# A change to a kernel

A Trainium2 kernel in Tile. Each change is traced through the code before it is run; then its result is given, and at the end why.

## The inputs

From the reference program:

~~~python
D_MODEL = 1024
BATCH = 1
SEQ = 4096
DEPTH = 1
CTX_LEN = 256
GRID_W = 64
D_HGRN = 512
HGRN_HEADS = 4
HGRN_HEAD_DIM = D_HGRN // HGRN_HEADS
HGRN_CHUNK = 64
D_CONV = 512
CONV_WIDTH = 31
D_MIX = D_HGRN + D_CONV
SPLITS = [D_HGRN, 2 * D_HGRN, 3 * D_HGRN, 4 * D_HGRN, 5 * D_HGRN,
          5 * D_HGRN + D_CONV, 5 * D_HGRN + 2 * D_CONV]
D_IN = 5 * D_HGRN + 3 * D_CONV
EPS = 1e-6
kernel_name = "hymba_hgrn2_conformer_dit_block"
_first_inputs = setup_inputs
_narrow_inputs = setup_inputs
_drawn_inputs = setup_inputs
def setup_inputs(seed: int = 0) -> dict:
    key = jax.random.key(seed)
    ks = jax.random.split(key, 20)
    nrm = jax.random.normal
    f32 = jnp.float32
    return {
        "x": nrm(ks[0], (BATCH, SEQ, D_MODEL), f32),
        "c": nrm(ks[1], (BATCH, D_MODEL), f32),
        "ctx": nrm(ks[2], (BATCH, CTX_LEN, D_MODEL), f32),
        "c_ctx": nrm(ks[3], (D_MODEL,), f32),
        "norm_g": 1.0 + 0.02 * nrm(ks[4], (DEPTH, D_MODEL), f32),
        "w_mod": 0.5 * D_MODEL ** -0.5 * nrm(ks[5], (DEPTH, D_MODEL, 3 * D_MODEL), f32),
        "b_mod": 0.02 * nrm(ks[6], (DEPTH, 3 * D_MODEL), f32),
        "w_in": D_MODEL ** -0.5 * nrm(ks[7], (DEPTH, D_MODEL, D_IN), f32),
        "lb_logits": 0.5 * nrm(ks[8], (DEPTH + 1, 2, D_HGRN), f32),
        "hgrn_norm_g": 1.0 + 0.02 * nrm(ks[9], (DEPTH, D_HGRN), f32),
        "conv_w": CONV_WIDTH ** -0.5 * nrm(ks[10], (DEPTH, CONV_WIDTH, D_CONV), f32),
        "conv_b": 0.02 * nrm(ks[11], (DEPTH, D_CONV), f32),
        "conv_ln_g": 1.0 + 0.02 * nrm(ks[12], (DEPTH, D_CONV), f32),
        "conv_ln_b": 0.02 * nrm(ks[13], (DEPTH, D_CONV), f32),
        "w_out": D_MIX ** -0.5 * nrm(ks[14], (DEPTH, D_MIX, D_MODEL), f32),
        "final_norm_g": 1.0 + 0.02 * nrm(ks[15], (D_MODEL,), f32),
    }
def setup_inputs(seed=0):
    import zlib
    import numpy as np
    out = dict(_first_inputs(seed))
    spreads = {}
    factors = {'ctx': 8.0,
     'c_ctx': 8.0,
     'norm_g': 8.0,
     'b_mod': 3.95,
     'hgrn_norm_g': 28.505,
     'conv_b': 24.531,
     'conv_ln_g': 40.192,
     'conv_ln_b': 39.072,
     'final_norm_g': 8.283}
    for name, (base, spread) in spreads.items():
        noise = np.random.default_rng([zlib.crc32(name.encode()), seed]).standard_normal(out[name].shape)
        drawn = base * np.exp(spread * noise) if base else spread * noise
        out[name] = __import__('jax').numpy.asarray(drawn.astype(out[name].dtype))
    for name, factor in factors.items():
        out[name] = (out[name] * factor).astype(out[name].dtype)
    return out
def setup_inputs(seed=0):
    out = dict(_narrow_inputs(seed))
    wider = {'hgrn_norm_g': 4.59, 'conv_ln_g': 4.67, 'conv_ln_b': 4.64, 'final_norm_g': 3.25}
    for name, times in wider.items():
        mean = out[name].mean()
        out[name] = (mean + times * (out[name] - mean)).astype(out[name].dtype)
    return out
def setup_inputs(seed=0):
    import zlib
    import numpy as np
    out = dict(_drawn_inputs(seed))
    spreads = {}
    factors = {}
    for name, (base, spread) in spreads.items():
        noise = np.random.default_rng([zlib.crc32(name.encode()), seed]).standard_normal(out[name].shape)
        drawn = base * np.exp(spread * noise) if base else spread * noise
        out[name] = __import__('jax').numpy.asarray(drawn.astype(out[name].dtype))
    for name, factor in factors.items():
        out[name] = (out[name] * factor).astype(out[name].dtype)
    return out
~~~

## The kernel

This version passes the check below. Parts that the changes do not touch are left out, as marked.

~~~python
from contextlib import ExitStack
import concourse.bass as bass
from concourse import mybir
from concourse._compat import with_exitstack
from concourse.masks import make_identity
F16 = mybir.dt.float16
BF16 = mybir.dt.bfloat16
F32 = mybir.dt.float32
F32R = mybir.dt.float32r
I32 = mybir.dt.int32
U8 = mybir.dt.uint8
AF = mybir.ActivationFunctionType
ALU = mybir.AluOpType
AX = mybir.AxisListType
PSUM = bass.MemoryType.PSUM
DRAM = bass.MemoryType.DRAM
P = 128
D = 1024
KC = D // P
T = 4096
TB = 256
NB = T // TB
CTX = 256
NH = 4
GW = 64
TAPS = 31
HALF = TAPS // 2
H = P // 2
# ... lines 29 to 31 left out
G_Q, G_ZF, G_ZB, G_V, G_GA, G_U, G_UG, G_GB = range(8)
R_C, R_CC = 0, 8
R_NG, R_BM, R_LB, R_HG, R_CB, R_LG, R_LBI = 0, 8, 32, 48, 52, 56, 60
NROW = 64
def merge(*gens):
    runs = []
    for n, g in gens:
        runs.append([0, n, g])
    while runs:
        r = min(runs, key=lambda r: r[0] / r[1])
        try:
            next(r[2])
            r[0] += 1
        except StopIteration:
            runs.remove(r)
def chain(*gs):
    for g in gs:
        yield from g
def part(g, n):
    for _ in range(n):
        next(g)
        yield
def idle(n):
    for _ in range(n):
        yield
# ... lines 57 to 63 left out
    for _ in range(3):
# ... lines 65 to 72 left out
def fap(t, off, dims):
    return bass.AP(t.tensor, t.offset + off, [list(t.ap[0])] + [list(d) for d in dims])
# ... lines 75 to 78 left out
):
# ... lines 80 to 83 left out
    sm = ctx.enter_context(tc.tile_pool(name="sm", bufs=2))
    dr = ctx.enter_context(tc.tile_pool(name="dr", bufs=1, space=DRAM))
    ps_pr = ctx.enter_context(tc.tile_pool(name="ps_pr", bufs=2, space=PSUM))
    ps_tr = ctx.enter_context(tc.tile_pool(name="ps_tr", bufs=2, space=PSUM))
    ps_lv = ctx.enter_context(tc.tile_pool(name="ps_lv", bufs=2, space=PSUM))
    ps_o = ctx.enter_context(tc.tile_pool(name="ps_o", bufs=2, space=PSUM))
# ... lines 90 to 97 left out
    s_b = const([P, NH, P], name="s_b")
    fb_all = const([P, T // P, NH], name="fb_all")
    lbv = const([P, 2, NH], name="lbv")
    oml = const([P, 2, NH], name="oml")
# ... lines 102 to 104 left out
    es = const([P, 2, 8], name="es")
    aTd = [dr.tile([P, 2, KC, TB], F16, tag=f"aTd{b}", name=f"aTd{b}") for b in range(NB)]
    opd = [dr.tile([P, NH * P], F32, tag=f"opd{g}", name=f"opd{g}") for g in range(T // P)]
    qbd = [dr.tile([P, NH * P], F32, tag=f"qbd{g}", name=f"qbd{g}") for g in range(T // P)]
# ... lines 109 to 138 left out
    def split_chunk(hi, lo, st, g, dve=False):
# ... lines 140 to 147 left out
    wp = ctx.enter_context(tc.tile_pool(name="wp", bufs=1))
    e1 = ctx.enter_context(tc.tile_pool(name="e1", bufs=1))
    with ExitStack() as s1:
        W = {g: wp.tile([P, 2, KC, 512], F16, tag=f"w{g}", name=f"w{g}") for g in (G_ZF, G_V, G_U, G_UG)}
        pair = wp.tile([P, 2, 2, KC, 512], F16, tag="pair", name="pair")
        W[G_ZB], W[G_Q] = pair[:, 0], pair[:, 1]
        m1 = s1.enter_context(tc.tile_pool(name="m1", bufs=1))
        marks = {"sig": []}
        def after(ins):
            return tc.issue_after(ins.ins)
        def prep(src, r0, which, aT, spread=False):
            xt, ssq = [], sm.tile([P, 2], F32, tag="xssq", name="xssq")
            for i in range(2):
                t = e1.tile([P, D], F32, tag="xt", name="xt", bufs=2)
                nc.sync.dma_start(t, src[r0 + i * P : r0 + (i + 1) * P, :])
                xt.append(t)
            for i in range(2):
                junk = e1.tile([P, D], BF16, tag="A", name="junk")
                nc.scalar.activation(junk, xt[i], AF.Square, accum_out=ssq[:, i : i + 1])
            yield
            r = sm.tile([P, 2], F32, tag="xr", name="xr")
            nc.vector.tensor_scalar(ssq, ssq, 1.0 / D, EPS, ALU.mult, ALU.add)
            rsqrt(nc, sm, r, ssq, 2, "xr")
            for i in range(2):
                nc.vector.tensor_scalar(xt[i], xt[i], r[:, i : i + 1], None, ALU.mult)
# ... lines 173 to 179 stand in the diff
                    if spread and hf:
                        ps = ps_o.tile([P, 2, TB], F32, tag="o", name="ps_x")
                    else:
                        ps = ps_tr.tile([P, 2, TB], F32, tag="tr", name="ps_x")
                    for kk in range(2):
                        k = hf * 4 + k2 * 2 + kk
                        for i in range(2):
                            nc.tensor.transpose(ps[:, kk, i * P : (i + 1) * P], xt[i][:, k * P : (k + 1) * P], ident)
                    for kk in range(2):
                        k = hf * 4 + k2 * 2 + kk
                        nc.scalar.activation(A[:, k2 * 2 + kk, :], ps[:, kk, :], AF.Identity,
                                             scale=gv[:, which, k : k + 1], bias=shv[:, which, k : k + 1])
                    yield
                sl = slice(hf * 4, hf * 4 + 4)
                nc.vector.tensor_copy(aT[:, 0, sl, :], A)
                marks["aT"] = nc.vector.tensor_tensor(aT[:, 1, sl, :], A, aT[:, 0, sl, :], ALU.subtract)
                yield
        N_PREP = 8
        def prep_rows(r0, aT):
            for i in range(2):
                t = e1.tile([P, D], F32, tag="xt", name="xt", bufs=2)
                hl = e1.tile([P, 2, D], F16, tag="A", name="hl")
                nc.sync.dma_start(t, x[r0 + i * P : r0 + (i + 1) * P, :])
                yield
                ssq = sm.tile([P, 1], F32, tag="xssq", name="xssq")
                nc.scalar.activation(hl[:, 0, :].bitcast(BF16), t, AF.Square, accum_out=ssq)
                nc.vector.tensor_scalar(ssq, ssq, 1.0 / D, EPS, ALU.mult, ALU.add)
                r = sm.tile([P, 1], F32, tag="xr", name="xr")
                rsqrt(nc, sm, r, ssq, 1, "xq")
                yield
                for sl in (slice(0, 512), slice(512, D)):
                    ts = t[:, sl]
                    nc.vector.scalar_tensor_tensor(ts, ts, r, gs[:, 0, sl], ALU.mult, ALU.mult)
                    yield
                    nc.vector.tensor_tensor(ts, ts, gs[:, 1, sl], ALU.add)
                    nc.scalar.copy(hl[:, 0, sl], ts)
                    yield
                    nc.vector.tensor_tensor(hl[:, 1, sl], ts, hl[:, 0, sl], ALU.subtract)
                    yield
                for j in range(2):
                    nc.sync.dma_start_transpose(aT[:, j, :, i * P : (i + 1) * P], hl[:, j, :])
        N_ROWS = 16
        def new_aT(b):
            return e1.tile([P, 2, KC, TB], F16, tag=f"aT{b % 2}", name="aT")
        def proj_cm(ps, w, aT, ct):
            for j in range(2):
                n = 0
                for wi, ai in PASSES:
                    for k in range(KC):
                        nc.tensor.matmul(ps[:, j, :], w[:, wi, k, (ct + j) * P : (ct + j + 1) * P], aT[:, ai, k, :],
                                         start=n == 0, stop=n == 23)
                        n += 1
                if j == 0:
                    yield
        def proj_v(which, aT, vt, i):
            pv = ps_pr.tile([P, 512], F32, tag="pr", name="pv")
            n = 0
            for wi, ai in PASSES:
                for k in range(KC):
                    nc.tensor.matmul(pv, aT[:, ai, k, i * P : (i + 1) * P], W[G_V][:, wi, k, :], start=n == 0, stop=n == 23)
                    n += 1
                    if n == 12:
# ... lines 242 to 274 stand in the diff
                n = t.shape[1]
                nc.sync.dma_start(t, win_rows(g, k, n))
                k += n
        def halves(t, n=4):
            return [t[:, i : i + n, :] for i in range(0, t.shape[1], n)]
        def scale_w(g, parts, gate=None):
            ssq = sm.tile([P, 8], F32, tag="ssq", name="ssq")
            k = 0
            for i, t in enumerate(parts):
                n = t.shape[1]
                nc.scalar.activation(W[g].bitcast(BF16)[:, 0, k : k + n, :], t, AF.Square, accum_out=ssq[:, i : i + 1])
# ... lines 286 to 291 left out
        def split_w(g, parts):
            k = 0
            for t in parts:
                n = t.shape[1]
                split_chunk(W[g][:, 0, k : k + n, :], W[g][:, 1, k : k + n, :], t, g, dve=k % 4 == 2)
                k += n
                yield
        sc32 = m1.tile([P, KC, 32], F32, tag="SD", name="sc32")
# ... lines 300 to 306 stand in the diff
            nc.sync.dma_start(cols[r0 : r0 + 8, :], src.rearrange("(r p) -> r p", p=P))
        MOD = (2, 3, 0, 1)
        for r0, src in ((R_NG, norm_g[0]), (R_BM, b_mod[0]), (R_LB, lb_logits.rearrange("a b n -> (a b n)")),
                        (R_HG, hgrn_norm_g[0]), (R_CB, conv_b[0]), (R_LG, conv_ln_g[0]), (R_LBI, conv_ln_b[0])):
# ... lines 311 to 317 stand in the diff
                                  w_mod[i * P : (i + n) * P, 512 * j : 512 * j + 512].rearrange("(k p) n -> p k n", p=P))
        load_mod(2, 4)
        aTc = new_aT(-1)
        prep_ctx = prep(cx, 0, 1, aTc, spread=True)
        next(prep_ctx)
        load_mod(3, 4)
        raws = {G_ZF: halves(raw(G_V), 2), G_ZB: halves(raw(G_UG), 2), G_V: halves(raw(G_U), 2)}
        load_w(G_ZF, raws[G_ZF])
# ... lines 326 to 332 left out
        nc.scalar.activation(sg2, cvec, AF.Sigmoid)
# ... lines 334 to 354 left out
            pm = ps_pr.tile([P, 512], F32, tag="pr", name="pm")
# ... lines 356 to 359 left out
                mr = m1.tile([P, 512], F32, tag="ub", name="mr", bufs=2)
# ... lines 361 to 389 left out
        with tc.high_priority():
            for _ in prep_ctx:
                pass
        load_w(G_ZB, raws[G_ZB])
        scale_w(G_ZB, raws[G_ZB], marks["sh"])
        evac_scale(G_ZB)
        with after(marks["aT"]):
            for _ in split_w(G_ZB, raws[G_ZB]):
                pass
        gs = m1.tile([P, 2, D], F32, name="gs")
        pgs = ps_lv.tile([P, 512], F32, tag="lv", name="pgs")
        gsr = m1.tile([KC, 2, P], F32, tag="KT", name="gsr", bufs=2)
        for i, t in enumerate((gv, shv)):
            nc.tensor.transpose(pgs[0:KC, i * P : (i + 1) * P], t[:, 0, :], ident)
        nc.vector.tensor_copy(gsr.rearrange("k a p -> k (a p)"), pgs[0:KC, 0 : 2 * P])
        nc.sync.dma_start(gsd.rearrange("a (k p) -> k a p", p=P), gsr)
        nc.sync.dma_start(gs, bass.AP(gsd.tensor, gsd.offset, [[0, P], [D, 2], [1, D]]))
        aT0 = new_aT(0)
# ... lines 408 to 415 stand in the diff
        nc.vector.tensor_tensor(it, it, ip, ALU.bitwise_xor)
        for li, h in enumerate(LEVELS):
            nc.vector.tensor_scalar(ip, it, li, None, ALU.logical_shift_right)
            nc.vector.tensor_scalar(masks[:, li, :], ip, 1, None, ALU.is_equal)
# ... lines 420 to 426 stand in the diff
                    with after(marks["sig"][0 if g == G_Q else 1]):
                        scale_w(g, raws[g])
                else:
# ... lines 430 to 474 stand in the diff
                    nc.tensor.matmul(pu[:, hd, :], K[:, ki, hd, :], V[:, vi, hd * P : (hd + 1) * P], start=n == 0, stop=n == 2)
            return pu
        def update(state, fcol, pu):
# ... lines 478 to 486 stand in the diff
                v = new_v()
                yield from proj_v(1, aTc, v.rearrange("p a b -> p (a b)"), i)
                vc.append(v)
# ... lines 490 to 575 stand in the diff
            for i in range(2):
                nc.vector.tensor_scalar(ar[i], gr[i], convw[:, i, HALF : HALF + 1], vec[:, R_CB + i : R_CB + i + 1], ALU.mult, ALU.add)
            yield
            for j in range(TAPS):
                dl = j - HALF
                if dl == 0:
                    continue
                lo, hi = max(0, -dl), min(GW, GW - dl)
                for i in range(2):
                    nc.vector.scalar_tensor_tensor(ar[i][:, :, lo:hi], gr[i][:, :, lo + dl : hi + dl], convw[:, i, j : j + 1],
                                                   ar[i][:, :, lo:hi], ALU.mult, ALU.add)
                    yield
            if b < NB - 1:
                nc.sync.dma_start(yrd[b], acc)
# ... lines 590 to 681 stand in the diff
                if not keep:
                    nc.sync.dma_start(ubd[2 * b + gi], ub.rearrange("p h t -> p (h t)"))
                yield
            if last:
                yield from backward(1, split_values(d["v"][1]))
                V = split_values(d["v"][0])
                yield from forward(0, V)
                yield from backward(0, V)
                yield from forward(1, split_values(d["v"][1]))
            else:
                for gi in range(2):
# ... lines 693 to 699 stand in the diff
                t = e1.tile([P, D], F32, tag="xt", name="wmt", bufs=2)
                nc.sync.dma_start(t, w_mod[k * P : (k + 1) * P, 2 * D : 3 * D])
                if k == 0:
                    nc.vector.tensor_scalar(acc, t, sc2[:, k, 0:1], None, ALU.mult)
                else:
                    nc.vector.scalar_tensor_tensor(acc, t, sc2[:, k, 0:1], acc, ALU.mult, ALU.add)
                yield
            bt = e1.tile([P, D], F32, tag="xt", name="bt", bufs=2)
            nc.sync.dma_start(bt, bass.AP(b_mod.tensor, b_mod.offset + 2 * D, [[0, P], [1, D]]))
            for j in range(2):
# ... lines 710 to 712 left out
                nc.vector.tensor_tensor(bt[:, sl], bt[:, sl], pg, ALU.add)
            nc.sync.dma_start(gtd, bt)
            yield
        def scale_w2(g):
            ssq = sm.tile([P, 8], F32, tag="ssq", name="ssq")
            for i in range(4):
                t = e1.tile([P, 2, 512], F32, tag="xt", name="wst", bufs=2)
                junk = e1.tile([P, 2, 512], BF16, tag="A", name="sqj")
# ... lines 721 to 728 left out
            t = e1.tile([P, 2 * 512], F32, tag="xt", name="wst", bufs=2)
            hl = e1.tile([P, 2, 2 * 512], F16, tag="A", name="hl")
# ... lines 731 to 738 left out
                gw = e1.tile([P, 2, 512], F32, tag="xt", name="gw", bufs=2)
                hl = e1.tile([P, 2, 512], F32R, tag="A", name="hl")
# ... lines 741 to 757 left out
        W2, late = {}, {}
        def load_w2():
            def gate_w(g, old):
                W2[g] = wp.tile([P, 2, KC, 512], F16, tag=f"w{old}", name=f"w2_{g}")
                for i in range(4):
                    nc.sync.dma_start(W2[g][:, :, 2 * i : 2 * i + 2, :].rearrange("p a k n -> p a (k n)"), w2d[g][i])
            def columns(b):
                nc.sync.dma_start(late["gu"][:, :, b * TB : (b + 1) * TB], gud[b])
            gate_w(G_GA, G_ZF)
            yield
            for b in range(NB - 2, NB - 6, -1):
                columns(b)
                yield
            gate_w(G_GB, G_UG)
            yield
            for b in range(NB - 6, -1, -1):
                columns(b)
            yield
            for n, old in ((0, G_U), (1, G_V)):
                W2[0, n] = wp.tile([P, KC, 512], F32R, tag=f"w{old}", name=f"wo0{n}")
# ... lines 778 to 780 left out
        blk = [{} for _ in range(NB)]
        aTs = {0: aT0}
        cur = {}
# ... lines 784 to 808 stand in the diff
                aTs[b + 2] = new_aT(b)
                gens.append((2 * N_ROWS, chain(idle(N_ROWS), prep_rows((b + 2) * TB, aTs[b + 2]))))
            if b == NB - 1:
                gens.append((N_W2, load_w2()))
            merge(*gens)
    with ExitStack() as s2:
        Wa, Wb = W2[G_GA], W2[G_GB]
        gu_all = late["gu"]
# ... lines 817 to 828 stand in the diff
                for wi, ai in PASSES:
                    for k in range(KC):
                        nc.tensor.matmul(ps, aT[:, ai, k, i * P : (i + 1) * P], Wa[:, wi, k, :], start=n == 0, stop=n == 23)
# ... lines 832 to 834 left out
                nc.scalar.activation(d["ga"][:, i, :], ps, AF.Silu, scale=es[:, 0, G_GA : G_GA + 1])
            d["gb"] = []
            for ct in (0, 2):
                ps = ps_pr.tile([P, 2, TB], F32, tag="pr", name="ps_gb")
                for j in range(2):
                    n = 0
                    for wi, ai in PASSES:
                        for k in range(KC):
                            nc.tensor.matmul(ps[:, j, :], Wb[:, wi, k, (ct + j) * P : (ct + j + 1) * P], aT[:, ai, k, :],
                                             start=n == 0, stop=n == 23)
                            n += 1
# ... lines 846 to 852 stand in the diff
                d["gb"].append(gb)
        N_GATE = 14
        def col_conv(b, d):
            yc = late["yc"] if b == NB - 1 else ycs[:, b % 2]
            d["yc"] = yc
            if b < NB - 1:
                nc.sync.dma_start(yc[:, 0:2, :], yrd[b])
            r0 = b * TB // GW
            nr = TB // GW
            for i in range(2):
                nc.vector.tensor_scalar(yc[:, 2 + i, :], gu_all[:, i, b * TB : (b + 1) * TB], convw[:, 2 + i, HALF : HALF + 1],
                                        vec[:, R_CB + 2 + i : R_CB + 3 + i], ALU.mult, ALU.add)
            yield
            for j in range(TAPS):
                dl = j - HALF
                lo, hi = max(r0, -dl), min(r0 + nr, GW - dl)
                if dl == 0:
                    continue
                for i in range(2):
                    if lo < hi:
                        ya = yc[:, 2 + i, (lo - r0) * GW : (hi - r0) * GW]
                        nc.vector.scalar_tensor_tensor(ya, gu_all[:, i, (lo + dl) * GW : (hi + dl) * GW], convw[:, 2 + i, j : j + 1],
                                                       ya, ALU.mult, ALU.add)
                    yield
        N_COL = 2 * TAPS - 1
        def load_group2(g, d):
# ... lines 879 to 886 left out
            ub = m2.tile([P, NH, P], F32, tag="ub", name="ub", bufs=1)
            nc.sync.dma_start(ub.rearrange("p h t -> p (h t)"), ubd[g])
            d[g] = (op, ub, qb)
        def group_in(g, d):
            gi = g % 2
            op, ub, qb = d[g]
            yc = d["yc"]
            tk = slice(gi * P, (gi + 1) * P)
            xt = e1.tile([P, D], F32, tag="xt", name="xt", bufs=2)
# ... lines 896 to 903 left out
            ps = ps_tr.tile([P, 512], F32, tag="tr", name="ps_c")
# ... lines 905 to 916 left out
            yn = e1.tile([P, NH, P], F32, tag="gu0", name="yn")
# ... lines 918 to 927 left out
            ps = ps_tr.tile([P, NH, P], F32, tag="tr", name="ps_d")
            for j in range(4):
                nc.tensor.transpose(ps[:, j, :], yn[:, j, :], ident)
            for j in range(4):
                nc.scalar.activation(yn[:, j, :], ps[:, j, :], AF.Silu, scale=vec[:, R_LG + j : R_LG + j + 1],
                                     bias=vec[:, R_LBI + j : R_LBI + j + 1])
# ... lines 934 to 936 left out
            nc.vector.tensor_tensor(op, op, d["ga"][:, gi, :].rearrange("p (h t) -> p h t", t=P), ALU.mult)
            yield
            for j in range(2):
                nc.vector.tensor_tensor(yn[:, 2 * j : 2 * j + 2, :], yn[:, 2 * j : 2 * j + 2, :], d["gb"][j][:, :, tk], ALU.mult)
# ... lines 941 to 945 left out
            ps = ps_tr.tile([P, NH, P], F32, tag="tr", name="ps_o")
# ... lines 947 to 991 left out
        fng = e1.tile([P, D], F32, tag="A", name="fng")
# ... lines 993 to 995 left out
        for g in range(NG, -1, -1):
            gens = []
# ... lines 998 to 1011 left out
            last = g % 2 == 1
# ... lines 1013 to 1017 left out
def kernel(**inputs):
# ... lines 1019 to 1025 left out
    for name in _INS:
        a = _np.ascontiguousarray(inputs[name])
        arrays[f"in_{name}_dram"] = a
        args.append(nc.dram_tensor(f"in_{name}_dram", a.shape, _mybir.dt.from_np(a.dtype), kind="ExternalInput").ap())
    for i, (shape, dtype) in enumerate(_OUTS):
        dt = _mybir.dt.from_np(_np.dtype(dtype))
        args.append(nc.dram_tensor(f"out_{i}_dram", shape, dt, kind="ExternalOutput").ap())
# ... lines 1033 to 1037 left out
~~~

## The check

Each version is built for the chip and then run in the instruction-level simulator with its race detector on. The run must end, and the outputs must be finite and agree with the reference within bounds. A version can fail by a data race, a semaphore race, a deadlock, NaN or inf, wrong values, a read of memory that it has not written, or a refusal by the build. The simulator fills memory that was never written with NaN and refuses most reads of bytes that still belong to an earlier tile. Tile gives a tile its slot at its first write; tiles of one tag take their slots in the order in which the code first writes them, while other ready work may be reordered; a deadlock over slots is found when the kernel is built.

## Change 1, to the kernel above

~~~diff
--- before.py
+++ after.py
@@ -173,7 +173,7 @@
             yield
             for hf in range(2):
                 if spread and hf:
-                    A = e1.tile([P, 4, TB], F32, tag="f", name="A2", bufs=2)
+                    A = e1.tile([P, 4, TB], F32, tag="f", name="A2")
                 else:
                     A = e1.tile([P, 4, TB], F32, tag="A", name="A")
                 for k2 in range(2):
@@ -242,33 +242,34 @@
                         yield
             nc.scalar.copy(vt, pv)
             yield
-        def proj_f(which, aT, fts):
+        def proj_f(which, aT, ft):
             for d, g in ((0, G_ZF), (1, G_ZB)):
                 for ct in (0, 2):
                     ps = ps_pr.tile([P, 2, TB], F32, tag="pr", name="ps_z")
                     yield from proj_cm(ps, W[g], aT, ct)
-                    for gi in range(2):
-                        ins = nc.scalar.activation(fts[gi][:, d, ct : ct + 2, :], ps[:, :, gi * P : (gi + 1) * P],
-                                                   AF.Sigmoid, scale=es[:, which, g : g + 1])
+                    ins = nc.scalar.activation(fap(ft, d * S2 + ct * P, [[P, 2], [S, 2], [1, P]]),
+                                               ps.rearrange("p h (g t) -> p h g t", t=P), AF.Sigmoid, scale=es[:, which, g : g + 1])
                     marks["sig"].append(ins)
-                    for gi in range(2):
-                        for j in range(2):
-                            fa = fts[gi][:, d, ct + j, :]
-                            nc.scalar.activation(fa, fa, AF.Identity, scale=oml[:, d, ct + j : ct + j + 1],
-                                                 bias=lbv[:, d, ct + j : ct + j + 1])
+                    for j in range(2):
+                        fa = ft[:, d, :, ct + j, :]
+                        nc.scalar.activation(fa, fa, AF.Identity, scale=oml[:, d, ct + j : ct + j + 1],
+                                             bias=lbv[:, d, ct + j : ct + j + 1])
                     yield
         masks = m1.tile([P, len(LEVELS), H], U8, name="masks")
         s_f = m1.tile([P, NH, P], F32, name="s_f")
         S = 512
+        S2 = 2 * S
         def raw(g):
             return W[g].rearrange("p a k n -> p (a k n)").bitcast(F32).rearrange("p (k n) -> p k n", n=512)
         def new_X():
-            return m1.tile([P, 4, S], F32, tag="X", name="X", bufs=2)
+            return m1.tile([P, 4, 2, S], F32, tag="X", name="X")
+        def staged_X():
+            return new_X().rearrange("p a g n -> p (a g) n")
         def small_tiles():
             res = []
-            for pool, tag, n, bufs in ((m1, "km", 3, 3), (e1, "gu0", 1, 1), (e1, "gu1", 1, 1), (e1, "gu2", 1, 1), (m1, "SD", 1, 1), (m1, "v16", 1, 1)):
+            for pool, tag, n, k, bufs in ((m1, "km", 2, 2, 2), (e1, "gu0", 1, 1, 1), (e1, "gu1", 1, 1, 1), (e1, "gu2", 1, 1, 1), (m1, "SD", 1, 1, 1)):
                 for _ in range(n):
-                    res.append(pool.tile([P, 1, 512], F32, tag=tag, name="raw", bufs=bufs))
+                    res.append(pool.tile([P, k, 512], F32, tag=tag, name="raw", bufs=bufs))
             return res
         def load_w(g, parts, k=0):
             for t in parts:
@@ -300,7 +301,7 @@
         nc.gpsimd.memset(sc32, 0.0)
         sel = const([P, 2], name="sel")
         nc.vector.tensor_reduce(sel, fap(ident, 0, [[1, 2], [32, 4]]), AX.X, ALU.add)
-        rows = m1.tile([NROW, P], F32, tag="v16", name="rows")
+        rows = m1.tile([NROW, P], F32, tag="KT", name="rows", bufs=2)
         cols = m1.tile([16, P], F32, tag="KT", name="cols", bufs=2)
         cwr = m1.tile([TAPS, 512], F32, tag="yr", name="cwr")
         for r0, src in ((R_C, c[0]), (R_CC, c_ctx)):
@@ -311,7 +312,7 @@
             n = src.shape[0] // P
             nc.gpsimd.dma_start(rows[r0 : r0 + n, :], src.rearrange("(r p) -> r p", p=P))
         nc.gpsimd.dma_start(cwr, conv_w)
-        mod_st = {2: halves(raw(G_UG)), 3: halves(raw(G_U)), 0: halves(raw(G_Q)), 1: [new_X(), new_X()]}
+        mod_st = {2: halves(raw(G_UG)), 3: halves(raw(G_U)), 0: halves(raw(G_Q)), 1: halves(staged_X())}
         def load_mod(j, n):
             for i in range(0, KC, n):
                 nc.sync.dma_start(mod_st[j][i // 4][:, i % 4 : i % 4 + n, :],
@@ -408,8 +409,8 @@
         prep_x0 = prep(x, 0, 0, aT0)
         next(prep_x0)
         load_w(G_V, raws[G_V])
-        it = e1.tile([P, H], I32, tag="q", name="it", bufs=2)
-        ip = e1.tile([P, H], I32, tag="q", name="ip", bufs=2)
+        it = m1.tile([P, H], I32, tag="ub", name="it", bufs=2)
+        ip = m1.tile([P, H], I32, tag="ub", name="ip", bufs=2)
         nc.gpsimd.iota(it, pattern=[[1, H]], base=0, channel_multiplier=0)
         nc.gpsimd.iota(ip, pattern=[[0, H]], base=0, channel_multiplier=1)
         nc.vector.tensor_scalar(ip, ip, H - 1, None, ALU.bitwise_and)
@@ -420,7 +421,7 @@
         def later_weights():
             for g in (G_V, G_Q, G_UG, G_U):
                 if g != G_V:
-                    raws[g] = halves(new_X(), 2) + halves(new_X(), 2) if g == G_Q else small_tiles()
+                    raws[g] = halves(staged_X(), 2) if g == G_Q else small_tiles()
                     load_w(g, raws[g])
                 i = {G_V: 0, G_Q: 1, G_UG: 2, G_U: 3}[g]
                 if i:
@@ -430,45 +431,46 @@
                     scale_w(g, raws[g])
                 evac_scale(g)
                 yield from split_w(g, raws[g])
-        N_LW = 4 + 4 + 8 + 8
-        def new_f(gi):
-            return e1.tile([P, 2, NH, P], F32, tag="f", name="f", bufs=2)
+        N_LW = 4 + 4 + 6 + 6
+        def new_f():
+            return e1.tile([P, 2, 2, NH, P], F32, tag="f", name="f")
         def new_v():
             return m1.tile([P, NH, P], F32, tag="v", name="v", bufs=2)
+        NF = 2 * 508
         def double_f(ft, FL, h):
-            n = S // (2 * h)
+            n = S2 // (2 * h)
             if h == 1:
-                a = fap(ft, 0, [[S, 2], [2, n]])
-                b = fap(ft, 1, [[S, 2], [2, n]])
+                a = fap(ft, 0, [[S2, 2], [2, n]])
+                b = fap(ft, 1, [[S2, 2], [2, n]])
             else:
-                a = fap(FL, flo(h), [[508, 2], [2, n]])
-                b = fap(FL, flo(h) + 1, [[508, 2], [2, n]])
-            nc.vector.tensor_tensor(fap(FL, flo(2 * h), [[508, 2], [1, n]]), a, b, ALU.mult)
+                a = fap(FL, flo(h), [[NF, 2], [2, n]])
+                b = fap(FL, flo(h) + 1, [[NF, 2], [2, n]])
+            nc.vector.tensor_tensor(fap(FL, flo(2 * h), [[NF, 2], [1, n]]), a, b, ALU.mult)
         def flo(h):
-            return {2: 0, 4: 256, 8: 384, 16: 448, 32: 480, 64: 496, 128: 504}[h]
+            return 2 * {2: 0, 4: 256, 8: 384, 16: 448, 32: 480, 64: 496, 128: 504}[h]
         def half(ft, FL, h, b):
-            n = S // (2 * h)
+            n = S2 // (2 * h)
             if h == 1:
-                return fap(ft, b, [[S, 2], [2, n]])
-            return fap(FL, flo(h) + b, [[508, 2], [2, n], [0, h]])
-        def xhalf(X, h, b, i0, step, cnt):
-            n = S // (2 * h)
-            dims = [[step, cnt], [2 * h, n]] + ([[1, h]] if h > 1 else [])
-            return fap(X, i0 * S + b * h, dims)
-        def split_keys(X, d):
+                return fap(ft, b, [[S2, 2], [2, n]])
+            return fap(FL, flo(h) + b, [[NF, 2], [2, n], [0, h]])
+        def xhalf(X, h, b, i0, cnt):
+            n = S2 // (2 * h)
+            dims = [[S2, cnt], [2 * h, n]] + ([[1, h]] if h > 1 else [])
+            return fap(X, i0 * S2 + b * h, dims)
+        def split_keys(X, gi, d):
             K = m1.tile([P, 2, S], F16, tag="KT", name="K", bufs=2)
-            kx = X[:, 3 * d, :]
+            kx = X[:, 3 * d, gi, :]
             nc.scalar.activation(K[:, 0, :], kx, AF.Copy, scale=2.0 ** 14)
             nc.vector.scalar_tensor_tensor(K[:, 1, :], kx, 2.0 ** 14, K[:, 0, :], ALU.mult, ALU.subtract)
             nc.sync.dma_start_transpose(kx.bitcast(F16).rearrange("p (c r) -> p c r", r=P), K.rearrange("p a n -> p (a n)"))
         def split_values(v):
-            V = m1.tile([P, 2, S], F16, tag="v16", name="v16")
+            V = m1.tile([P, 2, S], F16, tag="KT", name="v16", bufs=2)
             vr = v.rearrange("p h t -> p (h t)")
             nc.scalar.activation(V[:, 0, :], vr, AF.Copy, scale=2.0 ** -14)
             nc.vector.scalar_tensor_tensor(V[:, 1, :], vr, 2.0 ** -14, V[:, 0, :], ALU.mult, ALU.subtract)
             return V
-        def keys_to_u(X, V, d):
-            K = X[:, 3 * d, :].bitcast(F16).rearrange("p (a h r) -> p a h r", a=2, r=P)
+        def keys_to_u(X, gi, V, d):
+            K = X[:, 3 * d, gi, :].bitcast(F16).rearrange("p (a h r) -> p a h r", a=2, r=P)
             pu = ps_o.tile([P, NH, P], F32, tag="o", name="pu")
             for hd in range(NH):
                 for n, (ki, vi) in enumerate(PASSES):
@@ -478,9 +480,9 @@
             for hd in range(NH):
                 nc.vector.scalar_tensor_tensor(state[:, hd, :], state[:, hd, :], fcol[:, hd : hd + 1], pu[:, hd, :], ALU.mult, ALU.add)
         def new_FL():
-            return m1.tile([P, 2, 508], F32, tag="FL", name="FL", bufs=2)
+            return m1.tile([P, 2, NF], F32, tag="FL", name="FL")
         def context(out_d):
-            fc = [new_f(0), new_f(1)]
+            fc = new_f()
             yield from proj_f(1, aTc, fc)
             vc = []
             for i in range(2):
@@ -490,86 +492,84 @@
             out_d["c"] = (fc, vc)
         N_CTX = 14
         def context_states(fc, vc):
-            Xs, FLs = [], []
-            for gi in range(2):
-                X = new_X()
-                nc.vector.tensor_scalar(fap(X, 0, [[3 * S, 2], [1, S]]), fc[gi].rearrange("p d h t -> p d (h t)"), -1.0, 1.0, ALU.mult, ALU.add)
-                Xs.append(X)
-                FLs.append(new_FL())
+            X, FL = new_X(), new_FL()
+            nc.vector.tensor_scalar(fap(X, 0, [[3 * S2, 2], [1, S2]]), fc.rearrange("p d g h t -> p d (g h t)"), -1.0, 1.0, ALU.mult, ALU.add)
             h = 1
             while h < P:
-                for gi in range(2):
-                    X, FL = Xs[gi], FLs[gi]
-                    for d in range(2):
-                        n = S // (2 * h)
-                        xa = xhalf(X, h, d, 3 * d, S, 1)
-                        if h == 1:
-                            fa = fap(fc[gi], d * S + (1 - d), [[0, 1], [2, n]])
-                        else:
-                            fa = fap(FL, d * 508 + flo(h) + (1 - d), [[0, 1], [2, n], [0, h]])
-                        nc.vector.tensor_tensor(xa, xa, fa, ALU.mult)
-                    double_f(fc[gi], FL, h)
+                n = S2 // (2 * h)
+                for d in range(2):
+                    xa = xhalf(X, h, d, 3 * d, 1)
+                    if h == 1:
+                        fa = fap(fc, d * S2 + (1 - d), [[0, 1], [2, n]])
+                    else:
+                        fa = fap(FL, d * NF + flo(h) + (1 - d), [[0, 1], [2, n], [0, h]])
+                    nc.vector.tensor_tensor(xa, xa, fa, ALU.mult)
+                double_f(fc, FL, h)
                 yield
                 h *= 2
-            f0, f1 = FLs[0][:, :, 504:508], FLs[1][:, :, 504:508]
+            f0, f1 = FL[:, :, NF - 8 : NF - 4], FL[:, :, NF - 4 : NF]
             for gi in range(2):
                 for d in range(2):
-                    split_keys(Xs[gi], d)
+                    split_keys(X, gi, d)
             cf = const([P, 1], name="cf")
             nc.vector.tensor_scalar(cf, ra[:, 1:2], ta[:, 0:1], 2.0 ** -14, ALU.mult, ALU.mult)
             V = split_values(vc[0])
-            nc.scalar.activation(s_f, keys_to_u(Xs[0], V, 0), AF.Copy, scale=cf)
+            nc.scalar.activation(s_f, keys_to_u(X, 0, V, 0), AF.Copy, scale=cf)
             yield
             ub = m1.tile([P, NH, P], F32, tag="ub", name="ub", bufs=2)
-            nc.scalar.activation(ub, keys_to_u(Xs[0], V, 1), AF.Copy, scale=es[:, 1, G_V : G_V + 1])
+            nc.scalar.activation(ub, keys_to_u(X, 0, V, 1), AF.Copy, scale=es[:, 1, G_V : G_V + 1])
             yield
             V = split_values(vc[1])
-            nc.scalar.activation(s_b, keys_to_u(Xs[1], V, 1), AF.Copy, scale=es[:, 1, G_V : G_V + 1])
+            nc.scalar.activation(s_b, keys_to_u(X, 1, V, 1), AF.Copy, scale=es[:, 1, G_V : G_V + 1])
             yield
             uf = m1.tile([P, NH, P], F32, tag="ub", name="uf", bufs=2)
-            nc.scalar.activation(uf, keys_to_u(Xs[1], V, 0), AF.Copy, scale=cf)
+            nc.scalar.activation(uf, keys_to_u(X, 1, V, 0), AF.Copy, scale=cf)
             update(s_f, f1[:, 0, :], uf)
             update(s_b, f0[:, 1, :], ub)
             yield
         N_CST = 11
         def project_fq(aT, d):
-            d["f"] = [new_f(0), new_f(1)]
+            d["f"] = new_f()
             yield from proj_f(0, aT, d["f"])
-            d["q"] = [e1.tile([P, NH, P], F32, tag="q", name="q", bufs=2) for _ in range(2)]
+            d["q"] = q = e1.tile([P, 2, NH, P], F32, tag="q", name="q")
             for ct in (0, 2):
                 ps = ps_pr.tile([P, 2, TB], F32, tag="pr", name="ps_q")
                 yield from proj_cm(ps, W[G_Q], aT, ct)
-                for gi in range(2):
-                    nc.scalar.activation(d["q"][gi][:, ct : ct + 2, :], ps[:, :, gi * P : (gi + 1) * P], AF.Copy, scale=es[:, 0, G_Q : G_Q + 1])
+                nc.scalar.activation(fap(q, ct * P, [[P, 2], [S, 2], [1, P]]), ps.rearrange("p h (g t) -> p h g t", t=P), AF.Copy,
+                                     scale=es[:, 0, G_Q : G_Q + 1])
                 yield
         N_FQ = 12
-        def project_uv(b, aT, d):
+        def project_gu(b, aT, d):
             for ct in (0, 2):
-                ps = ps_pr.tile([P, 2, TB], F32, tag="pr", name="ps_g")
-                yield from proj_cm(ps, W[G_UG], aT, ct)
-                sg = m1.tile([P, 2, TB], F32, tag="km", name="sg", bufs=3)
-                nc.scalar.activation(sg, ps, AF.Sigmoid, scale=es[:, 0, G_UG : G_UG + 1])
-                yield
-                pu = ps_pr.tile([P, 2, TB], F32, tag="pr", name="ps_u")
-                yield from proj_cm(pu, W[G_U], aT, ct)
                 if b == NB - 1 and ct == 2:
+                    late["gu"] = wp.tile([P, 2, T], F32, tag="pair", name="gu_all")
                     gu = late["gu"][:, :, b * TB : (b + 1) * TB]
                 else:
                     gu = e1.tile([P, 2, TB], F32, tag=f"gu{(2 * b + ct // 2) % 3}", name="gu")
-                nc.vector.scalar_tensor_tensor(gu, pu, es[:, 0, G_U : G_U + 1], sg, ALU.mult, ALU.mult)
+                ps = ps_pr.tile([P, 2, TB], F32, tag="pr", name="ps_g")
+                yield from proj_cm(ps, W[G_UG], aT, ct)
+                nc.scalar.activation(gu, ps, AF.Sigmoid, scale=es[:, 0, G_UG : G_UG + 1])
+                yield
+                pu = ps_pr.tile([P, 2, TB], F32, tag="pr", name="ps_u")
+                yield from proj_cm(pu, W[G_U], aT, ct)
+                nc.vector.scalar_tensor_tensor(gu, pu, es[:, 0, G_U : G_U + 1], gu, ALU.mult, ALU.mult)
                 if ct == 0:
                     d["gu"] = gu
                 elif b < NB - 1:
                     nc.sync.dma_start(gud[b], gu)
                 yield
+        N_GU = 8
+        def project_v(aT, d):
             d["v"] = []
             for i in range(2):
                 v = new_v()
                 yield from proj_v(0, aT, v.rearrange("p a b -> p (a b)"), i)
                 d["v"].append(v)
-        N_UV = 12
+        N_V = 4
         def row_conv(b, d):
             gu = d["gu"]
+            if b == NB - 1:
+                late["yc"] = e1.tile([P, 4, TB], F32, tag="A", name="yc15")
             acc = late["yc"][:, 0:2, :] if b == NB - 1 else m1.tile([P, 2, TB], F32, tag="yr", name="yr")
             gr = [gu[:, i, :].rearrange("p (r w) -> p r w", w=GW) for i in range(2)]
             ar = [acc[:, i, :].rearrange("p (r w) -> p r w", w=GW) for i in range(2)]
@@ -590,92 +590,90 @@
             yield
         N_CONV = 2 * TAPS
         def hgrn(b, d):
-            fts, Xs, FLs = d["f"], [new_X(), new_X()], [new_FL(), new_FL()]
+            ft, q, X, FL = d["f"], d["q"], new_X(), new_FL()
             SD = m1.tile([P, 2, NH, H], F32, tag="SD", name="SD", bufs=1)
+            def new_km(name):
+                return m1.tile([P, 2, NH, P], F32, tag="km", name=name, bufs=2)
             def scores(keys, queries):
                 pl = ps_lv.tile([P, 2, NH, H], F32, tag="lv", name="pl")
                 for gi in range(2):
                     for hd in range(NH):
                         for t0 in (0, H):
-                            nc.tensor.matmul(pl[t0 : t0 + H, gi, hd, :], keys[gi][:, hd, t0 : t0 + H], queries(gi, hd, t0), start=True, stop=True)
+                            nc.tensor.matmul(pl[t0 : t0 + H, gi, hd, :], keys[:, gi, hd, t0 : t0 + H], queries(gi, hd, t0), start=True, stop=True)
                 return pl
-            kaps = []
-            for gi in range(2):
-                X, q = Xs[gi], d["q"][gi]
-                fr = fts[gi].rearrange("p d h t -> p d (h t)")
-                nc.scalar.activation(fap(X, 0, [[3 * S, 2], [1, S]]), fr, AF.Identity, scale=-1.0, bias=1.0)
-                qr = q.rearrange("p h t -> p (h t)")
-                nc.vector.tensor_tensor(X[:, 1, :], qr, fr[:, 1, :], ALU.mult)
-                nc.vector.tensor_tensor(X[:, 2, :], qr, fr[:, 0, :], ALU.mult)
-                kap = m1.tile([P, NH, P], F32, tag="km", name="kap", bufs=3)
-                nc.vector.tensor_tensor(kap.rearrange("p h t -> p (h t)"), X[:, 0, :], X[:, 3, :], ALU.add)
-                kaps.append(kap)
-                if gi == 1:
-                    pl = scores(kaps, lambda gi, hd, t0: d["q"][gi][:, hd, t0 : t0 + H])
-                    nc.scalar.copy(SD, pl)
-                yield
+            def grow(h):
+                xa, xb = xhalf(X, h, 0, 0, 2), xhalf(X, h, 1, 2, 2)
+                nc.vector.tensor_tensor(xa, xa, half(ft, FL, h, 1), ALU.mult)
+                nc.vector.tensor_tensor(xb, xb, half(ft, FL, h, 0), ALU.mult)
+                double_f(ft, FL, h)
+            fr = ft.rearrange("p d g h t -> p d (g h t)")
+            qr = q.rearrange("p g h t -> p (g h t)")
+            Xr = X.rearrange("p a g n -> p a (g n)")
+            for dirn in range(2):
+                nc.scalar.activation(Xr[:, 3 * dirn, :], fr[:, dirn, :], AF.Identity, scale=-1.0, bias=1.0)
+            for dirn in range(2):
+                nc.vector.tensor_tensor(Xr[:, 2 - dirn, :], qr, fr[:, dirn, :], ALU.mult)
+            kap = new_km("kap")
+            nc.vector.tensor_tensor(kap.rearrange("p g h t -> p (g h t)"), Xr[:, 0, :], Xr[:, 3, :], ALU.add)
+            yield
+            pl = scores(kap, lambda gi, hd, t0: q[:, gi, hd, t0 : t0 + H])
+            nc.scalar.copy(SD, pl)
+            yield
             for li, h in enumerate(LEVELS):
-                n = S // (2 * h)
-                kms = []
-                for gi in range(2):
-                    km = m1.tile([P, NH, P], F32, tag="km", name="km", bufs=3)
-                    kd = [[2 * h, n], [h, 2]] + ([[1, h]] if h > 1 else [])
-                    ks = [[2 * h, n], [3 * S + h, 2]] + ([[1, h]] if h > 1 else [])
-                    nc.scalar.copy(fap(km, 0, kd), fap(Xs[gi], 0, ks))
-                    kms.append(km)
-                qs = [[2 * h, H // (2 * h)], [S + h, 2]] + ([[1, h]] if h > 1 else [])
-                pl = scores(kms, lambda gi, hd, t0: fap(Xs[gi], S + hd * P + t0, qs))
-                for gi in range(2):
-                    f, X, FL = fts[gi], Xs[gi], FLs[gi]
-                    xa, xb = xhalf(X, h, 0, 0, S, 2), xhalf(X, h, 1, 2, S, 2)
-                    nc.vector.tensor_tensor(xa, xa, half(f, FL, h, 1), ALU.mult)
-                    nc.vector.tensor_tensor(xb, xb, half(f, FL, h, 0), ALU.mult)
-                    double_f(f, FL, h)
-                    if gi == 1:
-                        nc.vector.copy_predicated(SD, fap(masks, li * H, [[0, 2 * NH], [1, H]]), pl)
-                    yield
-            h = H
+                n = S2 // (2 * h)
+                km = new_km("km")
+                kd = [[2 * h, n], [h, 2]] + ([[1, h]] if h > 1 else [])
+                ks = [[2 * h, n], [3 * S2 + h, 2]] + ([[1, h]] if h > 1 else [])
+                nc.scalar.copy(fap(km, 0, kd), fap(X, 0, ks))
+                qs = [[2 * h, H // (2 * h)], [S2 + h, 2]] + ([[1, h]] if h > 1 else [])
+                pl = scores(km, lambda gi, hd, t0: fap(X, S2 + gi * S + hd * P + t0, qs))
+                yield
+                grow(h)
+                nc.vector.copy_predicated(SD, fap(masks, li * H, [[0, 2 * NH], [1, H]]), pl)
+                yield
             pl = ps_lv.tile([P, 2, NH, H], F32, tag="lv", name="pl")
             for gi in range(2):
                 for hd in range(NH):
                     lo, hi = slice(hd * P, hd * P + H), slice(hd * P + H, hd * P + P)
-                    nc.tensor.matmul(pl[0:H, gi, hd, :], Xs[gi][:, 0, lo], Xs[gi][:, 2, hi], start=True, stop=True)
-                    nc.tensor.matmul(pl[H:P, gi, hd, :], Xs[gi][:, 3, hi], Xs[gi][:, 1, lo], start=True, stop=True)
+                    nc.tensor.matmul(pl[0:H, gi, hd, :], X[:, 0, gi, lo], X[:, 2, gi, hi], start=True, stop=True)
+                    nc.tensor.matmul(pl[H:P, gi, hd, :], X[:, 3, gi, hi], X[:, 1, gi, lo], start=True, stop=True)
+            grow(H)
+            nc.vector.tensor_copy(fb_all[:, 2 * b : 2 * b + 2, :], FL[:, 1, NF - 8 : NF].rearrange("p (g h) -> p g h", h=NH))
+            yield
+            SC = new_km("SC")
+            SCr, SDr, plr = (t.rearrange("p g h t -> p (g h) t") for t in (SC, SD, pl))
+            for t0 in (0, H):
+                nc.scalar.copy(SCr[t0 : t0 + H, :, t0 : t0 + H], SDr[t0 : t0 + H])
+                nc.scalar.copy(SCr[t0 : t0 + H, :, H - t0 : P - t0], plr[t0 : t0 + H])
             for gi in range(2):
-                f, X, FL, g = fts[gi], Xs[gi], FLs[gi], 2 * b + gi
-                xa, xb = xhalf(X, h, 0, 0, S, 2), xhalf(X, h, 1, 2, S, 2)
-                nc.vector.tensor_tensor(xa, xa, half(f, FL, h, 1), ALU.mult)
-                nc.vector.tensor_tensor(xb, xb, half(f, FL, h, 0), ALU.mult)
-                double_f(f, FL, h)
+                g = 2 * b + gi
                 for dirn in (1, 0) if b == NB - 1 and gi else (0, 1):
-                    split_keys(X, dirn)
+                    split_keys(X, gi, dirn)
                 if b == NB - 1 and gi:
-                    nc.scalar.copy(late["qu"][:, 0].rearrange("p h t -> p (h t)"), X[:, 1, :])
+                    late["qu"] = e1.tile([P, 2, NH, P], F32, tag="xt", name="qu", bufs=2)
+                    nc.scalar.copy(late["qu"][:, 0].rearrange("p h t -> p (h t)"), X[:, 1, gi, :])
                 else:
-                    nc.sync.dma_start(qbd[g], X[:, 1, :])
-                nc.vector.tensor_copy(fb_all[:, g, :], FL[:, 1, 504:508])
+                    nc.sync.dma_start(qbd[g], X[:, 1, gi, :])
                 yield
             last = b == NB - 1
             def forward(gi, V):
-                X, v, g = Xs[gi], d["v"][gi], 2 * b + gi
-                SC = m1.tile([P, NH, P], F32, tag="km", name="SC", bufs=3)
-                for t0 in (0, H):
-                    nc.scalar.copy(SC[t0 : t0 + H, :, t0 : t0 + H], SD[t0 : t0 + H, gi])
-                    nc.scalar.copy(SC[t0 : t0 + H, :, H - t0 : P - t0], pl[t0 : t0 + H, gi])
-                pu = keys_to_u(X, V, 0)
+                v, g = d["v"][gi], 2 * b + gi
+                pu = keys_to_u(X, gi, V, 0)
                 yield
                 po = ps_o.tile([P, NH, P], F32, tag="o", name="po")
                 for hd in range(NH):
-                    nc.tensor.matmul(po[:, hd, :], SC[:, hd, :], v[:, hd, :], start=True, stop=False)
-                    nc.tensor.matmul(po[:, hd, :], X[:, 2, hd * P : (hd + 1) * P], s_f[:, hd, :], start=False, stop=True)
-                update(s_f, FLs[gi][:, 0, 504:508], pu)
+                    nc.tensor.matmul(po[:, hd, :], SC[:, gi, hd, :], v[:, hd, :], start=True, stop=False)
+                    nc.tensor.matmul(po[:, hd, :], X[:, 2, gi, hd * P : (hd + 1) * P], s_f[:, hd, :], start=False, stop=True)
+                update(s_f, FL[:, 0, NF - 8 + 4 * gi : NF - 4 + 4 * gi], pu)
+                if last and gi == 0:
+                    late["op"] = e1.tile([P, 2, NH, P], F32, tag="xt", name="op", bufs=2)
                 osb = late["op"][:, gi] if last else m1.tile([P, NH, P], F32, tag="ub", name="osb", bufs=2)
                 nc.scalar.activation(osb, po, AF.Copy, scale=es[:, 0, G_V : G_V + 1])
                 if not last:
                     nc.sync.dma_start(opd[g], osb.rearrange("p h t -> p (h t)"))
                 yield
             def backward(gi, V):
-                pu = keys_to_u(Xs[gi], V, 1)
+                pu = keys_to_u(X, gi, V, 1)
                 keep = last and gi
                 ub = late["qu"][:, 1] if keep else m1.tile([P, NH, P], F32, tag="ub", name="ub", bufs=2)
                 nc.scalar.activation(ub, pu, AF.Copy, scale=es[:, 0, G_V : G_V + 1])
@@ -693,7 +691,7 @@
                     V = split_values(d["v"][gi])
                     yield from forward(gi, V)
                     yield from backward(gi, V)
-        N_HGRN = 22
+        N_HGRN = 23
         def gate_rows():
             acc = e1.tile([P, D], F32, tag="A", name="gacc")
             for k in range(KC):
@@ -784,25 +782,17 @@
         lw = later_weights()
         merge((N_CTX, context(cur)), (8, part(lw, 8)), (N_PREP, prep_x0))
         aTs[1] = new_aT(1)
-        merge((N_CST, context_states(*cur["c"])), (N_FQ, project_fq(aTs[0], blk[0])), (N_LW - 8, lw), (N_ROWS, prep_rows(TB, aTs[1])))
+        fq0 = chain(project_fq(aTs[0], blk[0]), project_gu(0, aTs[0], blk[0]))
+        merge((N_CST, context_states(*cur["c"])), (N_FQ + N_GU, fq0), (N_LW - 8, lw), (N_ROWS, prep_rows(TB, aTs[1])))
         for b in range(NB):
             d = blk[b]
             if b < NB - 2:
                 nc.sync.dma_start(aTd[b], aTs[b])
-            elif b == NB - 1:
-                late["gu"] = wp.tile([P, 2, T], F32, tag="pair", name="gu_all")
-                late["yc"] = e1.tile([P, 4, TB], F32, tag="A", name="yc15")
-                late["qu"] = e1.tile([P, 2, NH, P], F32, tag="xt", name="qu", bufs=2)
-                late["op"] = e1.tile([P, 2, NH, P], F32, tag="xt", name="op", bufs=2)
-            gens = [(N_HGRN, hgrn(b, d)), (N_CONV * 5 // 4, chain(idle(N_CONV // 4), row_conv(b, d)))]
-            proj = [project_uv(b, aTs[b], d)]
-            n_proj = N_UV
+            gens = [(N_HGRN, hgrn(b, d)), (N_CONV, row_conv(b, d))]
+            proj = [project_v(aTs[b], d)]
             if b + 1 < NB:
-                proj.append(project_fq(aTs[b + 1], blk[b + 1]))
-                n_proj += N_FQ
-            else:
-                n_proj *= 2
-            gens.append((n_proj, chain(*proj)))
+                proj += [project_fq(aTs[b + 1], blk[b + 1]), project_gu(b + 1, aTs[b + 1], blk[b + 1])]
+            gens.append((N_V + N_FQ + N_GU, chain(*proj)))
             if b in side:
                 gens.append((26, chain(*side[b])))
             if b + 2 < NB:
@@ -817,12 +807,14 @@
         m2 = s2.enter_context(tc.tile_pool(name="m2", bufs=1, reuse_waits="tile"))
         ops = m2.tile([P, 2, NH, P], F32, name="ops")
         ycs = None
+        gas = e1.tile([P, 2, 2, 512], F32, tag="f", name="gas")
+        gbs = e1.tile([P, 2, 2, TB], F32, tag="q", name="gbs")
         def load_block(b, d):
             d["aT"] = new_aT(NB - 1)
             nc.sync.dma_start(d["aT"], aTd[b])
         def gates(b, d):
             aT = d["aT"]
-            d["ga"] = e1.tile([P, 2, 512], F32, tag="f", name="ga", bufs=2)
+            d["ga"] = gas[:, b % 2]
             for i in (1, 0):
                 ps = ps_pr.tile([P, 512], F32, tag="pr", name="ps_ga")
                 n = 0
@@ -846,7 +838,7 @@
                             if n % 16 == 0 or n == 24:
                                 yield
                 if b % 2:
-                    gb = e1.tile([P, 2, TB], F32, tag="q", name="gb", bufs=2)
+                    gb = gbs[:, ct // 2]
                 else:
                     gb = e1.tile([P, 2, TB], F32, tag=f"gu{2 - ct // 2}", name="gb")
                 nc.scalar.activation(gb, ps, AF.Silu, scale=es[:, 0, G_GB : G_GB + 1])
~~~

### Trace

1. The hunks in order.
 - `prep`: `A2` in tag `f` falls to the pool default of one buffer.
 - `proj_f`: one `ft` for both chunks, one Sigmoid per `ct`, two Identity passes. New `S2 = 1024`; `X` becomes one `[P,4,2,512]`; `small_tiles` takes 2 `km` tiles of 2 rows plus `gu0`, `gu1`, `gu2`, `SD`.
 - `rows` moves to tag `KT`; `mod_st[1]` and `raws[G_Q]` use `staged_X()`; `it`, `ip` move to `ub`.
 - `N_LW` becomes 4+4+6+6; `f`, `q`, `FL` become single tiles; `v16` moves into `KT`.
 - `context_states`, `hgrn`: both chunks per instruction, `SC` built once, `N_HGRN = 23`.
 - `project_uv` splits into `project_gu` and `project_v`; `gu` takes the sigmoid in place; the `late` tiles are created inside generators.
 - Driver: `project_gu(0)` joins the merge before the loop; `project_gu(b+1)` runs in block b. Tail: `gas`, `gbs`.

2. Space. `f` is 2×4 KiB before, 8 KiB after. `q` is 2×2, then 4. `X` is 2×8, then 16. `FL` is 2×4064 B, then 8128 B. `km` is 3×2 KiB, then 2×4, so +2 KiB. `v16` loses 2 KiB. The net is zero. `gas` takes 8 KiB and `gbs` 4 KiB, equal to their tags.

3. Index arithmetic. `flo(128) = 1008`, with n = 1024/256 = 4 at h = 128 via `double_f(h=64)`: n = 1024/128 = 8, so 1008..1015 is written, and `NF = 1016`. Gate columns `NF-8+4*gi` are chunk gi's four heads. For `h = 1`, `ks` takes `X` rows 0 and 3 through `3 * S2 + h` with n = 512, the last element being 3·1024+1+1022 = 4095 of 4096. These close inside their tiles. The new activation output `[[P,2],[S,2],[1,P]]` matches the `p h g t` view in order.

4. Slots of `KT`, two buffers: could `rows` and `cols` block `gsr`? Both are loaded at the start; their transposes are in left-out lines, so no more is claimed there. In `hgrn` each `K` ends with its transposing DMA, and each `V` with `keys_to_u`; at most one `V` is held while the next is written. That closes for the printed part.

5. Slot of `f`: does `project_fq(b+1)` write it before `hgrn(b)` is done? `ft` is read last in `grow(1)`, the fourth `hgrn` call (count 3, ratio 3/23 = 0.13). The first Sigmoid is proj call 6 (5/24 = 0.21). The release needs no later project work, so no cycle.

6. Slot of `gu`: `project_gu(b+1)` at `ct == 2` uses tag `(2b+3)%3`, the slot of block b's row-convolution input. Its first write is at 21/24, while `row_conv(b)` still has steps to trace. Is this a cycle? The remaining `row_conv` steps need only `gu`, `convw` and `acc`, none of which come from `project_gu(b+1)`. The write waits for the release; other ready work proceeds. Closed.

7. `late["gu"]` in tag `pair`: its first write is in `project_gu(NB-1)`, chained after `project_fq(NB-1)`, the last reader of `W[G_ZB]` and `W[G_Q]`. `columns` runs in the last block, after the name exists. `late["qu"]` is written in `hgrn` before `backward(1)`; `late["op"]` is created in `forward(0)`, before `forward(1)`. Closed.

8. The driver before the loop: who writes `W[G_UG]` and `W[G_U]` before `project_gu(0)` reads them? The first merge gives `part(lw, 8)`, covering `G_V` (4 parts) and `G_Q` (4 parts). The remaining 12 `lw` calls are `G_UG` calls 1–6 and `G_U` calls 7–12. Every part ends in one `yield` of `split_w`. Part rows for `G_U`: call 7 gives k = 0,1; call 8 gives 2,3; calls 9, 10, 11, 12 give k = 4, 5, 6, 7.

9. The pacing. `merge` runs the smallest `r[0] / r[1]`, the first in the list on a tie; the list is states 11, `fq0` 20, `lw` 12, rows 16. `project_fq` yields 8 + 4 = 12 times, so `fq0` call 13 is the first half of `proj_cm(ps, W[G_UG], ...)`, at ratio 12/20 = 0.60. By then `lw` stands at 8 (7/12 = 0.583 has run), so `G_UG` is complete. Call 14 finishes it and writes the sigmoid.

10. Call 15 is `yield from proj_cm(pu, W[G_U], aT, ct)`, at 14/20 = 0.70. `lw` stands at 9: its ninth call ran at 8/12 = 0.667, its tenth needs 0.75. So three `G_U` parts have been split: k = 0 to 4. The matmuls loop `for k in range(KC)`, thus read k = 5, 6, 7 before their writers are traced. Call 16 (0.75) ties with `lw`'s tenth, and `fq0` is earlier in the list, so the same three are missing. Call 19 (0.90) has `lw` at 11 and misses k = 7; call 20 (0.95) is complete.

11. Does the dependency tracker mend this? It orders accesses as traced: the early matmul reads come first, and the later `split_chunk` writes wait for them as write-after-read. So there is no race, yet the read takes what the tile then holds.

12. What it holds. `W[G_U]` had been `raw(G_U)`, loaded as `raws[G_V] = halves(raw(G_U), 2)`, float32 rows of w_in. `scale_w(G_U)` in `lw` call 7 overwrites only `W[g].bitcast(BF16)[:, 0, ...]` with squares. The half `[:, 1, 5:8, :]`, bytes 13 to 16 KiB, still has float32 words from rows 6 and 7. It is the same tile and written memory, so no unwritten-read refusal applies. `PASSES` itself is left out, but 24 matmuls over 8 k and the hi/lo split indicate that wi = 1 is used.

13. Read as F16, the low half of each float32 word is mantissa bits; about one in 32 has all five exponent bits set, thus NaN or inf. Each output channel of calls 15 and 16 contracts 3×128 such entries, each of call 19 contracts 128; with half of the columns being low halves, those channels meet several. `pu` then carries NaN or inf, and `nc.vector.scalar_tensor_tensor(gu, pu, ...)` puts it in block 0's `gu`, hence in the row convolution and `gud[0]`, and so in the column convolution.

14. Could a deadlock come first? `gu0`'s sigmoid waits for the raw `G_U` part 2 split (`lw` call 9), which precedes call 15. `gu1`'s waits for part 3, which waits for the matmuls of calls 15 and 16; the only slots they need are the two `pr` banks, and the parts k = 0 to 4 that they wait for were split before. No cycle.

15. Weighing: the stale weight read follows from fixed trace order, so every schedule meets it. The values are non-finite with near certainty; merely wrong finite values are the lesser alternative. The forecast is NaN or inf.

Verdict before the run: it produces NaN or inf (chance of passing: 4 in 100).

### Result

The version produced NaN or inf.

~~~text
NonfiniteError: the PE array's copy of I-1520's weights has 252 nan elements, 1.5380859375%
~~~

## Trying a fix

Step 10 found it. The message's 252 NaNs are 1.538% of a 128×128 weight block, near one in 32 of its low-half columns, as step 13 counts. A repair must trace all of `lw` before `fq0` call 15. Raising `lw`'s merge weight does so and leaves the early `project_gu(0)` in place.

~~~diff
--- before.py
+++ after.py
@@ -784,5 +784,5 @@
         aTs[1] = new_aT(1)
         fq0 = chain(project_fq(aTs[0], blk[0]), project_gu(0, aTs[0], blk[0]))
-        merge((N_CST, context_states(*cur["c"])), (N_FQ + N_GU, fq0), (N_LW - 8, lw), (N_ROWS, prep_rows(TB, aTs[1])))
+        merge((N_CST, context_states(*cur["c"])), (N_FQ + N_GU, fq0), (N_FQ + N_GU, lw), (N_ROWS, prep_rows(TB, aTs[1])))
         for b in range(NB):
             d = blk[b]
~~~

With weight 20, `lw` makes its twelfth call at 11/20 = 0.55. The first `W[G_UG]` matmuls come at 12/20 and the first `W[G_U]` matmuls at 14/20, so both weights are split in full. No tile is added, and the order of writes within `gu0` and `gu1` stays. What remains is a fault in the tail or in the last block that the NaNs hid, where left-out lines decide when `gas` and `gbs` are reused. Chance of passing: 82 in 100.

The patched version passed the check.

The run confirms that full splitting of `W[G_U]` before its first matmul removes the NaNs, and no tail fault shows in the simulator; the patched version was not run on a chip. The patch cures the fault and keeps the whole change. It gives up some of the interleaving of `lw` with `fq0`. An `idle` in the chain before `project_gu(0, ...)` would be another place. That was not run. With the weight of `fq0` left at 20 it would need at least five idle calls, since the first `W[G_U]` matmuls must then come after ratio 11/12.

## Why change 1 failed

A dependency tracker follows the traced order, so a matmul traced before the split of its weight takes what the tile then holds. Here `fq0` call 15 read all eight k of `W[G_U]` when only k = 0 to 4 had been traced as split. The starting kernel ran `project_uv` only in the block loop, after this merge had finished, and that protected the read. A chip would be harmed too: it would multiply the same stale bytes.

The trace in hindsight. Steps 8 to 10 decided it and hold on a recount, the tie at 0.75 and the miss of k = 7 at call 19 included.

Step 12 inferred from the left-out `PASSES` that wi = 1 is used; the count of NaNs supports it. Step 5 assumes that `LEVELS`, left out, starts at 1, and step 4 leaves `rows` and `cols` to unseen lines. The patched version, which shares those lines, settles that none of them causes a deadlock in the build or in the simulated run. The message stops at the weights, so the spread into `gu` in step 13 was not observed.

To carry over. When a consumer moves into a weighted merge with its producer, compute each one's call ratio at the first read and check that every part of the weight that it reads is traced as written by then. Tracked dependencies keep the traced order and do not correct it.
